# A change to a kernel

A Trainium2 kernel in raw Bass. Each change is traced through the code before it is run; then its result is given, and at the end why.

## The inputs

From the reference program:

~~~python
D_MODEL = 2048
BATCH = 1
SEQ = 512
DEPTH = 1
CHUNK = 64
N_MEM = 256
RMS_EPS = 1e-5
NEG_INF = -1e30
A_HEAD_DIM = 64
A_WIDTH = D_MODEL // 4
A_HEADS = A_WIDTH // A_HEAD_DIM
A_PREV_CHUNKS = 8
A_MAX_REL = 128
B_HEAD_DIM = 64
B_WIDTH = D_MODEL // 2
B_HEADS = B_WIDTH // B_HEAD_DIM
B_LORA_W = 64
B_LORA_A = 64
B_LORA_V = 32
B_LORA_G = 160
B_GN_EPS = 64e-5
C_HEAD_DIM = 64
C_WIDTH = D_MODEL // 4
C_HEADS = C_WIDTH // C_HEAD_DIM
C_KV_HEADS = 2
C_KV_WIDTH = C_KV_HEADS * C_HEAD_DIM
C_WINDOW = 128
C_PREV_CHUNKS = C_WINDOW // CHUNK - 1
T5_BUCKETS = 32
T5_MAX_DIST = 128
MIX_WIDTH = A_WIDTH + B_WIDTH + C_WIDTH
X_HEADS = 4
X_HEAD_DIM = 128
X_WIDTH = X_HEADS * X_HEAD_DIM
D_FF = 4 * D_MODEL
B_SHIFT_SIZES = (B_WIDTH, B_WIDTH, B_WIDTH, B_LORA_W, B_LORA_A, B_LORA_G)
B_SHIFT_WIDTH = sum(B_SHIFT_SIZES)
B_SHIFT_SPLITS = [int(i) for i in np.cumsum(B_SHIFT_SIZES)[:-1]]
B_OFF = 3 * A_WIDTH
C_OFF = B_OFF + B_SHIFT_WIDTH
~~~

The reference program's inputs, by name, type and shape:

~~~text
x: float32 [1, 512, 2048]
mem: float32 [1, 256, 2048]
norm_mix: float32 [1, 2048]
w_in: float32 [1, 2048, 5664]
w_vres_down: float32 [0, 2048, 32]
w_out: float32 [1, 2048, 2048]
a_rel_bias: float32 [1, 257, 8]
rwkv_mu: float32 [1, 3360]
rwkv_mu_vres: float32 [0, 32]
rwkv_w0: float32 [1, 1024]
rwkv_w_up: float32 [1, 64, 1024]
rwkv_a0: float32 [1, 1024]
rwkv_a_up: float32 [1, 64, 1024]
rwkv_v0: float32 [0, 1024]
rwkv_v_up: float32 [0, 32, 1024]
rwkv_g_up: float32 [1, 160, 1024]
rwkv_k_k: float32 [1, 1024]
rwkv_k_a: float32 [1, 1024]
rwkv_r_k: float32 [1, 16, 64]
rwkv_ln_w: float32 [1, 1024]
rwkv_ln_b: float32 [1, 1024]
c_sinks: float32 [1, 8]
t5_bias: float32 [32, 8]
norm_x: float32 [1, 2048]
norm_mem: float32 [1, 2048]
x_wq: float32 [1, 2048, 512]
x_wk: float32 [1, 2048, 512]
x_wv: float32 [1, 2048, 512]
x_wo: float32 [1, 512, 2048]
norm_mlp: float32 [1, 2048]
mlp_w1: float32 [1, 2048, 8192]
mlp_w2: float32 [1, 8192, 2048]
norm_final: float32 [2048]
~~~

## The kernel

This version passes the check below. Parts that the changes do not touch are left out, as marked.

~~~python
from contextlib import ExitStack
import numpy as np
import concourse.bass as bass
from concourse import mybir
F32 = mybir.dt.float32
F32R = mybir.dt.float32r
ALU = mybir.AluOpType
ACT = mybir.ActivationFunctionType
P = 128
SEQ, D, N_MEM, D_FF = 512, 2048, 256, 8192
TT = SEQ // P
KT = D // P
L = 64
NC = SEQ // L
PAIRS = 8
# ... lines 16 to 35 left out
RMS_EPS, GN_EPS = 1e-5, 64e-5
# ... lines 37 to 44 left out
B = 32
def hybrid_layer(nc, x, x_turned, mem_turned, gains, w_lora, w_pairs, w_rest, w_down, pair_prm, fin_prm, gup_tail, lora_mu,
                 a_line, c_line, sinks, norm_final, out):
    top = ExitStack()
    with top:
        def alloc(stack):
            return lambda name, shape, dt=F32: stack.enter_context(nc.sbuf_tensor(name, shape, dt))
        def sem(name):
            return top.enter_context(nc.semaphore(name))
        sb = alloc(top)
# ... lines 55 to 67 left out
        scr_y = nc.dram_tensor("scr_y", (PAIRS, P, SEQ), F32).ap()
        scr_qkv = nc.dram_tensor("scr_qkv", (QKV // 3, 3, P, SEQ), F32).ap()
        lay1, lay2, lay3 = ExitStack(), ExitStack(), ExitStack()
        s1 = alloc(lay1)
        x_t = s1("x_t", [P, KT, SEQ])
        x_sq = s1("x_sq", [P, 4, SEQ])
        x_sum = s1("x_sum", [P, SEQ])
        lay1.close()
# ... lines 76 to 87 stand in the diff
        aT, b_tok, k_tok, v_tok = two("a_dec"), two("b_tok"), two("k_tok"), two("v_tok")
        makT, mrbT = two("makT"), two("mrbT")
        rms_row, ones = s2("rms_row", [P, SEQ]), s2("ones", [P, P])
        mrkT, invT = two("mrkT"), two("invT")
        g_pad = s2("g_pad", [P, NC, L + 1])
        g_last = s2("g_last", [P, 2, NC])
        z_s, u_s = s2("z_s", [P, L]), s2("u_s", [P, L])
        st_s, st_g = s2("state", [P, 2, L]), s2("state_decayed", [P, L])
        prm, prm2 = s2("prm", [P, N_PRM + P]), s2("prm2", [P, 3])
        fprm, gup2 = s2("fprm", [P, 2 + P]), s2("gup2", [P, P])
# ... lines 98 to 108 stand in the diff
        bonv = [bonus_v[:, i, :] for i in range(3)]
        m128 = bonus_v[:, :, :].rearrange("p a b -> p (a b)")[:, 0:10 * P].rearrange("p (i n) -> p i n", n=P)
        lay2.close()
        s3 = alloc(lay3)
        h = s3("h", [P, TT, D])
        m_tmp = ExitStack()
        s5 = alloc(m_tmp)
        sum_hi = s5("sum_hi", [P, 7, 2, SEQ // 2], F32R)
        raw_tmp = ExitStack()
        sums = alloc(raw_tmp)("sums", [P, 7, 2, SEQ // 2])
        raw_tmp.close()
        sum_lo = s5("sum_lo", [P, 7, 2, SEQ // 2], F32R)
# ... lines 121 to 125 left out
        m_tmp.close()
# ... lines 127 to 134 left out
        x_tmp = ExitStack()
        s4 = alloc(x_tmp)
# ... lines 137 to 143 left out
        x_tmp.close()
        s6 = alloc(lay3)
# ... lines 146 to 150 left out
        relu_t = s6("relu_t", [P, 2, SEQ])
        inv_row = diag[:, :, :].rearrange("p a b -> p (a b)")
        lay3.close()
        s = {n: sem(n) for n in """
            rq_ready sq_ready sum_ready row_mm row_mean row_root row_ready in_done memt_in gain_in prm_in fprm_in lmu_in consts ones_set zeroed pool_step
            ssq_act ms_ready rms_sqrt tr_mm norm_hi norm_lo
            w_hi_done w_split w_used in_evac lora_shift lora_act
            small_prm shifted zw_mm za_mm zw_ev za_ev sq_k ss_mm ss_max ss_sqrt cum_ready g_ready bon_in bon_mm bon_ev
# ... lines 159 to 165 stand in the diff
            f_done r_done raw_done s_ready mh_done ml_done
            t_ready op_hi op_split op_used op_evac squares_done last_done last_root
            out_ready out_scaled out_stored
            """.split()}
        xt_in = [sem(f"xt_in{u}") for u in range(UNITS)]
        w_landed = [sem(f"w_landed{i}") for i in range(RAW)]
        b_landed = [sem(f"b_landed{i}") for i in range(4)]
        def part(c):
            return slice(c * L, (c + 1) * L)
        HALF = (slice(0, L), slice(L, P))
        T_PER_PAIR, X_PER_PAIR = len(LEVELS) + 1, len(LEVELS)
        def block_rows(k):
            return slice(k * B, (k + 1) * B)
        def block_cols(c, k):
            return slice(c * L + k % 2 * B, c * L + (k % 2 + 1) * B)
        def packed(c):
            return slice(c * B, (c + 1) * B)
        def chunks(buf):
            return buf[:, :].rearrange("p (c t) -> p c t", c=NC)
        def bank(b):
            return ps[:, b, :]
        def in_bank(g, m):
            return bank(m if g else 4 + m)
        def falling(v):
            return v[:, ::-1]
        def over_chunks(m):
            return m.rearrange("p (o t) -> p o t", o=1).to_broadcast([P, NC, m.shape[-1]])
        def packed_chunks(v):
            return v.rearrange("p (c t) -> p c t", c=NC)
# ... lines 195 to 341 left out
        def _(pool):
            steps = [0]
            def step(ins):
                steps[0] += 1
                ins.then_inc(s["pool_step"], 1)
                pool.wait_ge(s["pool_step"], steps[0])
            step(nc.gpsimd.memset(ones[:, :], 1.0))
            pool.sem_inc(s["ones_set"], 1)
            step(nc.gpsimd.memset(ident[:, :], 0.0))
            step(nc.gpsimd.affine_select(out=ident[:, :], in_=ident[:, :], compare_op=ALU.not_equal, fill=1.0,
# ... lines 352 to 357 left out
            for i, (cmp, base) in enumerate(((ALU.is_gt, 0), (ALU.is_ge, 0))):
                step(nc.gpsimd.memset(m128[:, i, :], 1.0))
                step(nc.gpsimd.affine_select(out=m128[:, i, :], in_=m128[:, i, :], compare_op=cmp, fill=0.0,
                                             base=base, pattern=[[1, P]], channel_multiplier=-1))
            def level(dst, b):
                step(nc.gpsimd.memset(dst, 0.0))
                v = dst.rearrange("p (n t) -> p n t", t=2 * b)
                step(nc.gpsimd.memset(v[:, :, 0:b], 1.0))
                step(nc.gpsimd.affine_select(out=v, in_=v, compare_op=ALU.is_ge, fill=0.0, base=-b,
                                             pattern=[[-2 * b, P // (2 * b)], [0, 2 * b]], channel_multiplier=1))
                step(nc.gpsimd.affine_select(out=v, in_=v, compare_op=ALU.is_ge, fill=0.0, base=2 * b - 1,
                                             pattern=[[2 * b, P // (2 * b)], [0, 2 * b]], channel_multiplier=-1))
            level(m128[:, 2, :], 1)
            for i, b in enumerate(LEVELS):
                level(m128[:, 3 + i, :], b)
            for dst, src in ((mk_up, 0), (mk_upi, 1)):
                for hf in HALF:
                    step(nc.gpsimd.tensor_copy(dst[hf, :], m128[hf, src, hf]))
            for k in range(4):
                rows = block_rows(k)
                step(nc.gpsimd.tensor_copy(eye_b[rows, :], ident[rows, rows]))
                step(nc.gpsimd.tensor_copy(mk_1[rows, :], m128[rows, 2, rows]))
                for i in range(len(LEVELS)):
                    step(nc.gpsimd.tensor_copy(mk_lev[rows, i, :], m128[rows, 3 + i, rows]))
            for hf in HALF:
# ... lines 383 to 392 stand in the diff
                step(nc.gpsimd.memset(invT[i][:, :], 0.0))
            for i in range(3):
                step(nc.gpsimd.memset(pad[i][:, 0:1], 0.0))
            step(nc.gpsimd.memset(g_pad[:, :, 0:1], 1.0))
            pool.sem_inc(s["consts"], 1)
            for g in range(G_C, G_IN):
                (q, elem), _, (f, fin) = stages(g)
                if elem and q < PAIRS - 1:
                    pool.wait_ge(s["bon_ev"], q + 1)
                    pool.dma_start(prm[:, :], pair_prm[q + 1]).then_inc(s["prm_in"], 16)
                if g == G_IN - 2:
                    pool.wait_ge(s["y_mm"], PAIRS)
                    pool.dma_start(h[:, 2:4, :].rearrange("p t (u n) -> p (t u) n", n=2 * N_MEM),
                                   mem_turned.rearrange("u p n -> p u n")).then_inc(s["memt_in"], 16)
                if fin:
                    pool.wait_ge(s["rstd_ready"], f + 1)
                    step(nc.gpsimd.tensor_tensor(yc[:, :], yc[:, :], ysq[:, :], ALU.mult))
                    pool.wait_ge(s["fprm_in"], 32 * (f + 1))
                    step(nc.gpsimd.tensor_scalar(yc[:, :], yc[:, :], col(fprm, 0), col(fprm, 1), ALU.mult, ALU.add))
                    step(nc.gpsimd.tensor_tensor(yc[:, :], yc[:, :], bonv[f % 3][:, :], ALU.add))
                    pool.wait_ge(s["gate_ev"], f + 1)
                    nc.gpsimd.tensor_tensor(yc[:, :], yc[:, :], gs[:, :], ALU.mult).then_inc(s["y_fin"], 1)
                    pool.wait_ge(s["y_fin"], f + 1)
                    pool.dma_start(scr_y[f], yc[:, :]).then_inc(s["y_stored"], 16)
# ... lines 417 to 470 left out
        def _(act):
# ... lines 472 to 484 left out
            def square_sum(t, j, src, junk):
                nc.scalar.activation(junk, src, ACT.Square, accum_out=ssq[:, t, j:j + 1])
                act.drain()
# ... lines 488 to 491 left out
            def load_tables(func):
                nc.scalar.activation(tiny[:, :], ident[:, 0:1], func)
                act.drain()
# ... lines 495 to 505 left out
            def squared(j, kt, dst, src):
                if kt >= 4:
                    act.wait_ge(s["sum_ready"], KT * j + kt - 3)
                nc.scalar.activation(dst[:, kt % 4, :], src[:, kt, :], ACT.Square).then_inc(s["sq_ready"], 1)
# ... lines 510 to 512 left out
            def turned_hi(k, nb, gidx, tile):
                for kt in range(4 * nb, 4 * nb + 4):
                    act.wait_ge(s["tr_mm"], KT * (k - 2) + kt + 1)
                    copy(tile(kt), bank(turn_bank(k, kt)), scale=gain[:, gidx, kt:kt + 1]).then_inc(s["norm_hi"], 1)
# ... lines 517 to 527 left out
            def position(p, g):
                (q, elem), _, (f, fin) = stages(g)
                par = q % 2
                if g == G_IN - 1 and p == 8:
                    act.wait_ge(s["memt_in"], 16)
                    act.wait_ge(s["y_stored"], 16 * PAIRS)
# ... lines 534 to 536 left out
                if p == 0 and elem:
                    act.wait_ge(s["small_prm"], q + 1)
                    act.wait_ge(s["zw_mm"], q + 1)
                    nc.scalar.activation(sg[:, :], bank(4), ACT.Tanh, scale=0.5,
                                         bias=col(prm2, HALF_W0)).then_inc(s["zw_ev"], 1)
                    act.wait_ge(s["za_mm"], q + 1)
                    nc.scalar.activation(aa[:, :], bank(5), ACT.Tanh, scale=0.5,
                                         bias=col(prm2, HALF_A0)).then_inc(s["za_ev"], 1)
                if p == 2 and elem:
                    act.wait_ge(s["shifted"], q + 1)
                    nc.scalar.activation(pad[0][:, 1:1 + SEQ], kk_[:, :], ACT.Square,
                                         scale=col(prm, K_K)).then_inc(s["sq_k"], 1)
                if p == 3 and fin:
# ... lines 550 to 555 stand in the diff
                    copy(v_tok[par][:, :], bank(3)).then_inc(s["vtok_ev"], 1)
                if p == 4 and elem:
                    act.wait_ge(s["cum_ready"], q + 1)
                    nc.scalar.activation(g_pad[:, :, 1:1 + L], chunks(cs), ACT.Exp, scale=-LOGW).then_inc(s["g_ready"], 1)
                    nc.scalar.activation(g_inv[:, :], cs[:, :], ACT.Exp, scale=LOGW).then_inc(s["g_ready"], 1)
                if p == 5 and fin:
                    act.wait_ge(s["gate_mm"], f + 1)
                    copy(gs[:, :], bank(5)).then_inc(s["gate_ev"], 1)
                if p == 6 and elem:
                    act.wait_ge(s["ss_max"], q + 1)
                    nc.scalar.activation(pad[1][:, 1:1 + SEQ], pad[1][:, 1:1 + SEQ], ACT.Sqrt).then_inc(s["ss_sqrt"], 1)
                if p == 7 and fin:
                    act.wait_ge(s["var_eps"], f + 1)
                    nc.scalar.activation(ysq[:, :], ysq[:, :], ACT.Sqrt).then_inc(s["var_sqrt"], 1)
                if p == 7 and elem:
                    load_tables(ACT.Exp)
                if p == 9 and elem:
                    act.wait_ge(s["ktok_mm"], q + 1)
                    copy(k_tok[par][:, :], bank(3)).then_inc(s["ktok_ev"], 1)
                if p == 13 and elem:
                    act.wait_ge(s["btok_mm"], q + 1)
                    copy(b_tok[par][:, :], bank(3)).then_inc(s["btok_ev"], 1)
                if p == 22 and elem:
                    act.wait_ge(s["turned"], T_PER_PAIR * (q + 1))
                    for k in range(4):
                        rows, first = block_rows(k), k % 2 * B
                        copy(chunks(invT[par])[rows, :, first:first + B], packed_chunks(inv_b[:, :])[rows])
                if p == 23 and elem:
                    act.wait_ge(s["xT_mm"], q + 1)
                    for k in (0, 2):
                        rows = block_rows(k)
                        last = copy(chunks(invT[par])[rows, :, B:L], packed_chunks(ps[:, 3, 0:NC * B])[rows])
                    last.then_inc(s["xT_ev"], 1)
            for g in range(G_IN):
                _, (c, chain), (f, fin) = stages(g)
                if fin:
                    act.wait_ge(s["y_mm"], f + 1)
                    if f:
                        act.wait_ge(s["y_stored"], 16 * f)
                    copy(yc[:, :], bank(7)).then_inc(s["y_ev"], 1)
                for u in range(UNITS):
# ... lines 597 to 606 left out
                    if g == 1 and u == 0:
                        act.wait_ge(s["lora_shift"], 1)
                        nc.scalar.activation(lora[0:L, 0, :], lora[0:L, 0, :], ACT.Tanh).then_inc(s["lora_act"], 1)
                        nc.scalar.activation(lora[:, 1:3, :], lora[:, 1:3, :], ACT.Tanh, scale=0.5).then_inc(s["lora_act"], 1)
                    if chain:
                        act.wait_ge(s["z_mm"], NC * c + u + 1)
                        copy(z_s[:, :], ps[:, 6, 0:L]).then_inc(s["z_ev"], 1)
                    position(3 * u, g)
                    if chain:
                        act.wait_ge(s["u_mm"], NC * c + u + 1)
                        copy(u_s[:, :], ps[:, 6, L:2 * L]).then_inc(s["u_ev"], 1)
# ... lines 618 to 635 left out
            def att_step(st):
# ... lines 637 to 642 left out
                if n >= 0 and n % 4 == 3:
                    t = n // 4
                    act.wait_ge(s["o_mm"], n + 1)
                    copy(act_hi[:, t if t < 4 else t + 8, :], bank(7)).then_inc(s["o_hi"], 1)
# ... lines 647 to 676 left out
            for kb in range(2):
                act.wait_ge(s["xvt_mm"], kb + 1)
                copy(xv_tok[:, kb, :], bank(6)).then_inc(s["xvt_ev"], 1)
            for st in range(16 + 3):
# ... lines 681 to 695 left out
                if n >= 0 and n % 4 == 3:
                    act.wait_ge(s["xo_mm"], n + 1)
                    copy(mid_hi[:, n // 4, :], bank(4 + (n // 4) % 2)).then_inc(s["xo_hi"], 1)
# ... lines 699 to 716 left out
            def mid_squares(c, last=False):
                def square_hi(a):
                    nc.scalar.activation(quarter(sum_hi, a), quarter(sums, a), ACT.Square).then_inc(s["mh_done"], 1)
                def square(a):
                    nc.scalar.activation(quarter(sums, a), quarter(sums, a), ACT.Square).then_inc(s["raw_done"], 1)
# ... lines 722 to 783 left out
        def _(dve):
            V = nc.vector
            def lo(n, slot, dst, high):
                dve.wait_ge(s["w_hi_done"], n + 1)
                V.tensor_tensor(dst, w_raw[:, slot, 0:dst.shape[-1]], high.bitcast(F32),
                                ALU.subtract).then_inc(s["w_split"], 1)
# ... lines 790 to 795 left out
            def square_sum(t, j, src, junk):
                V.tensor_tensor_reduce(out=junk, in0=src, in1=src, scale=1.0, scalar=0.0,
                                       op0=ALU.mult, op1=ALU.add, accum_out=ssq[:, t, j:j + 1])
                dve.drain()
            def inverse_rms(k, tiles, parts):
                dve.wait_ge(s["ssq_act"], k - 1)
                V.tensor_reduce(rms[:, 0:tiles], ssq[:, 0:tiles, 0:parts], axis=mybir.AxisListType.X, op=ALU.add)
                dve.drain()
                V.tensor_scalar(rms[:, 0:tiles], rms[:, 0:tiles], 1.0 / D, RMS_EPS, ALU.mult, ALU.add).then_inc(s["ms_ready"], 1)
                dve.wait_ge(s["rms_sqrt"], k - 1)
                V.reciprocal(rms[:, 0:tiles], rms[:, 4:4 + tiles])
                dve.drain()
            def summed(j, kt, total, sq):
# ... lines 809 to 811 left out
                else:
                    dve.wait_ge(s["sum_ready"], KT * j + kt)
                    V.tensor_tensor(total, total, sq[:, kt % 4, :], ALU.add).then_inc(s["sum_ready"], 1)
            def row_mean(j, row, b, n):
                dve.wait_ge(s["row_mm"], j + 1)
                V.tensor_scalar(row, ps[:, b, 0:n], 1.0 / D, RMS_EPS, ALU.mult, ALU.add).then_inc(s["row_mean"], 1)
# ... lines 818 to 820 left out
            def gained_lo(k, kt, gidx, dst_hi, dst_lo, src):
                dve.wait_ge(s["norm_hi"], KT * k + kt + 1)
                V.scalar_tensor_tensor(dst_lo[:, kt, :], src[:, kt, :], gain[:, gidx, kt:kt + 1],
                                       dst_hi[:, kt, :].bitcast(F32), ALU.mult, ALU.subtract).then_inc(s["norm_lo"], 1)
# ... lines 825 to 828 left out
            def turned_lo(k, nb, gidx, tile_hi, tile_lo):
                for kt in range(4 * nb, 4 * nb + 4):
                    dve.wait_ge(s["norm_hi"], KT * k + kt + 1)
                    V.scalar_tensor_tensor(tile_lo(kt), bank(turn_bank(k, kt)), gain[:, gidx, kt:kt + 1],
                                           tile_hi(kt).bitcast(F32), ALU.mult, ALU.subtract).then_inc(s["norm_lo"], 1)
# ... lines 834 to 842 left out
            T1, T2 = pad[0][:, 1:1 + SEQ], pad[1][:, 1:1 + SEQ]
            ka_col, rk_col, kk_col = col(prm, K_A), col(prm, R_K), col(prm, K_K)
            def masked(dst, b, m):
                return V.tensor_tensor(chunks(dst), ps[:, b, :].rearrange("p (c t) -> p c t", c=NC),
# ... lines 847 to 849 left out
            def turn_inverse(q):
                if q:
                    dve.wait_ge(s["xT_ev"], q)
                dve.drain()
                V.transpose(inv_b[:, :], inv[:, :]).then_inc(s["turned"], 1)
            def position(p, g):
                (q, elem), _, (f, fin) = stages(g)
                par = q % 2
                if g == G_IN - 1 and p == 8:
                    dve.wait_ge(s["memt_in"], 16)
                    dve.wait_ge(s["y_stored"], 16 * PAIRS)
# ... lines 861 to 863 left out
                if p == 0 and elem:
                    dve.wait_ge(s["prm_in"], 16 * (q + 1))
                    V.tensor_scalar(prm2[:, 0:2], prm[:, W0:W0 + 2], 0.5, None, ALU.mult)
                    V.tensor_scalar(prm2[:, 2:3], ka_col, -1.0, 1.0, ALU.mult, ALU.add).then_inc(s["small_prm"], 1)
                    dve.wait_ge(s["in_evac"], 3 * (q + G_PAIR + 1))
                    for dst, src in zip((rr, kk_, vv), pad):
                        V.tensor_tensor(dst[:, :], src[:, 0:SEQ], src[:, 1:1 + SEQ], ALU.subtract)
                if p == 1 and elem:
                    dve.drain()
                    for i, (dst, src) in enumerate(zip((rr, kk_, vv), pad)):
                        last = V.scalar_tensor_tensor(dst[:, :], dst[:, :], col(prm, MU_R + i), src[:, 1:1 + SEQ],
                                                      ALU.mult, ALU.add)
                    last.then_inc(s["shifted"], 1)
                if p == 2 and elem:
                    dve.wait_ge(s["zw_ev"], q + 1)
                    V.tensor_scalar(sg[:, :], sg[:, :], 0.5, 0.5, ALU.mult, ALU.add)
                    dve.wait_ge(s["za_ev"], q + 1)
                    V.tensor_scalar(aa[:, :], aa[:, :], 0.5, 0.5, ALU.mult, ALU.add)
                if p == 3 and elem:
# ... lines 883 to 905 stand in the diff
                if p == 8 and elem:
                    V.reciprocal(T2[:, SEQ // 2:], T2[:, SEQ // 2:])
                    dve.drain()
                    V.scalar_tensor_tensor(kkn[:, :], kk_[:, :], kk_col, T2, ALU.mult, ALU.mult)
                if p == 8 and elem:
                    dve.drain()
                    V.scalar_tensor_tensor(chunks(aT[par]), chunks(kkn), -1.0, g_pad[:, :, 0:L],
                                           ALU.mult, ALU.mult).then_inc(s["ab_ready"], 1)
                if p == 9 and elem:
                    V.tensor_tensor(aa[:, :], aa[:, :], kkn[:, :], ALU.mult)
                if p == 10 and elem:
                    dve.drain()
                    V.tensor_tensor(aa[:, :], aa[:, :], g_inv[:, :], ALU.mult).then_inc(s["bt_ready"], 1)
                if p == 10 and elem:
                    dve.wait_ge(s["bon_mm"], q + 1)
                    if q >= 3:
                        dve.wait_ge(s["y_fin"], q - 2)
                    V.tensor_tensor(bonv[q % 3][:, :], bank(5), vv[:, :], ALU.mult).then_inc(s["bon_ev"], 1)
# ... lines 924 to 928 left out
                if p == 12 and elem:
                    dve.wait_ge(s["mabT_mm"], q + 1)
                    masked(m_abT, 5, mk_up[:, :])
                    V.tensor_tensor(packed_chunks(inv[:, :]), packed_chunks(ps[:, 4, 0:NC * B]), over_chunks(mk_1[:, :]),
                                    ALU.mult)
                if p == 13 and elem:
                    dve.drain()
                    V.tensor_tensor(packed_chunks(inv[:, :]), packed_chunks(inv[:, :]), over_chunks(eye_b[:, :]),
                                    ALU.add).then_inc(s["inv_init"], 1)
                    turn_inverse(q)
                if p == 13 and fin:
                    dve.wait_ge(s["var_sqrt"], f + 1)
                    V.reciprocal(ysq[:, :], ysq[:, :]).then_inc(s["rstd_ready"], 1)
                if p >= 14 and p % 2 == 0 and elem:
                    lv = (p - 14) // 2
                    dve.wait_ge(s["t_mm"], T_PER_PAIR * q + lv + 1)
                    if lv < len(LEVELS):
                        V.tensor_tensor(packed_chunks(t_lev[:, :]), packed_chunks(ps[:, 4, 0:NC * B]),
                                        over_chunks(mk_lev[:, lv, :]), ALU.mult).then_inc(s["t_ev"], 1)
                    else:
                        V.tensor_copy(t_lev[:, :], ps[:, 4, 0:NC * B]).then_inc(s["t_ev"], 1)
# ... lines 950 to 952 left out
                if p >= 15 and p % 2 == 1 and elem:
                    lv = (p - 15) // 2
                    if lv < len(LEVELS):
                        dve.wait_ge(s["x_mm"], X_PER_PAIR * q + lv + 1)
                        V.tensor_tensor(inv[:, :], inv[:, :], ps[:, 5, 0:NC * B], ALU.add).then_inc(s["x_ev"], 1)
# ... lines 958 to 976 left out
            for g in range(G_IN):
                _, (c, chain), _ = stages(g)
                for u in range(UNITS):
# ... lines 980 to 990 left out
                    if g == 1 and u == 0:
# ... lines 992 to 998 left out
                        dve.drain()
# ... lines 1000 to 1003 left out
                    if g == 1 and u == 1:
                        dve.wait_ge(s["lora_act"], 2)
                        V.tensor_scalar(lora[:, 1:3, :], lora[:, 1:3, :], 0.5, 0.5, ALU.mult,
                                        ALU.add).then_inc(s["lora_act"], 1)
                    if chain and u:
                        dve.drain()
                        V.tensor_scalar(st_g[:, :], st_s[:, u % 2, :], g_last[:, c % 2, u:u + 1], None, ALU.mult)
                    for third in range(3):
                        if chain and third == 2 and u < NC - 1:
                            dve.wait_ge(s["s_mm"], (NC - 1) * c + u + 1)
                            dst, gl = st_s[:, (u + 1) % 2, :], g_last[:, c % 2, u:u + 1]
                            if u == 0:
                                V.tensor_scalar(dst, ps[:, 6, 2 * L:3 * L], gl, None, ALU.mult).then_inc(s["s_ev"], 1)
                            else:
                                dve.drain()
                                V.scalar_tensor_tensor(dst, ps[:, 6, 2 * L:3 * L], gl, st_g[:, :],
                                                       ALU.mult, ALU.add).then_inc(s["s_ev"], 1)
# ... lines 1021 to 1025 left out
            def att_divide(n, half):
                kind, keys, j = unit_of(n)[0], unit_of(n)[4], slot_of(n, half)
                dve.wait_ge(s["p_exp"], 2 * n + half + 1)
                if kind == "C":
                    V.tensor_tensor(att_c[:, j, 2:3], att_c[:, j, 2:3], att_c[:, j, 3:4], ALU.add)
                    dve.drain()
                V.reciprocal(att_c[:, j, 0:1], att_c[:, j, 2:3])
                dve.drain()
                V.tensor_scalar(att_p[:, j, 0:keys], att_p[:, j, 0:keys], att_c[:, j, 0:1], None,
                                ALU.mult).then_inc(s["p_ready"], 1)
            def att_max(n, half):
# ... lines 1037 to 1042 left out
                V.tensor_tensor_reduce(out=att_p[:, j, 0:keys], in0=ps[:, 4 + half, 0:keys],
                                       in1=falling(bias_of(hd)[:, 0:keys]), scale=1.0, scalar=-3e38,
                                       op0=ALU.add, op1=ALU.max, accum_out=att_c[:, j, 0:1]).then_inc(s["sc_max"], 1)
# ... lines 1046 to 1059 left out
            def att_out_lo(st):
                n = st - 1
                if n >= 0 and n % 4 == 3:
# ... lines 1063 to 1065 left out
                    V.tensor_tensor(act_lo[:, mt, :], bank(7), act_hi[:, mt, :].bitcast(F32),
                                    ALU.subtract).then_inc(s["o_lo"], 1)
            def add_set(units, par, nb, seams=None):
                if seams is None:
                    dve.wait_ge(s["w_used"], units)
                for t in range(TT):
# ... lines 1072 to 1076 left out
                    V.tensor_tensor(dst, dst, bank(4 * par + t), ALU.add).then_inc(s["bank_evac"], 1)
# ... lines 1078 to 1087 left out
            for g in range(G_XK, G_XQ):
                for u in range(UNITS):
# ... lines 1090 to 1102 left out
                    if 4 <= v < 4 + PAIRS:
                        dve.wait_ge(s["y_hi"], v - 3)
                        V.tensor_tensor(act_lo[:, v, :], y_in[:, v - 4, :], act_hi[:, v, :].bitcast(F32),
                                        ALU.subtract).then_inc(s["y_lo"], 1)
# ... lines 1107 to 1126 left out
            for st in range(16 + 3):
# ... lines 1128 to 1139 left out
                if 0 <= n < 16:
                    dve.wait_ge(s["xp_exp"], n + 1)
                    V.reciprocal(x_c[:, n % 4, 0:1], x_c[:, n % 4, 2:3])
                    dve.drain()
# ... lines 1144 to 1146 left out
                if n >= 0 and n % 4 == 3:
                    dve.wait_ge(s["xo_hi"], n // 4 + 1)
                    V.tensor_tensor(mid_lo[:, n // 4, :], bank(4 + (n // 4) % 2), mid_hi[:, n // 4, :].bitcast(F32),
                                    ALU.subtract).then_inc(s["xo_lo"], 1)
# ... lines 1151 to 1158 left out
            def op_lo(c, n):
                dve.wait_ge(s["op_hi"], 14 * c + n + 1)
                V.tensor_tensor(b_lo[:, n % 2, :], b_raw[:, product(n)[1], :], b_hi[:, n % 2, :].bitcast(F32),
                                ALU.subtract).then_inc(s["op_split"], 1)
            def combine(dst, a, b):
                V.tensor_tensor(b_raw[:, dst, :], b_raw[:, a, :], b_raw[:, b, :], ALU.subtract).then_inc(s["t_ready"], 1)
# ... lines 1165 to 1189 left out
            def op_add(c, n):
# ... lines 1191 to 1194 left out
                for t in range(2):
                    dst = h[:, 2 * i + t, cols]
                    V.tensor_tensor(dst, dst, bank(2 * SET_OF[n] + t), ALU.add).then_inc(s["op_evac"], 1)
# ... lines 1198 to 1205 left out
            def sum_low(c, a, high, sums_read):
                dve.wait_ge(s["mh_done"], 7 * c + high)
# ... lines 1208 to 1211 left out
                V.tensor_tensor(quarter(*low_of(a)), quarter(sums, a), quarter(sum_hi, a).bitcast(F32),
                                ALU.subtract).then_inc(s["ml_done"], 1)
# ... lines 1214 to 1250 left out
            for u in range(UNITS):
# ... lines 1252 to 1259 left out
                if u == 5:
                    dve.wait_ge(s["row_mm"], 3)
                    V.tensor_copy(inv_row, bank(0)).then_inc(s["op_evac"], 2)
# ... lines 1263 to 1284 left out
            def finish(t):
# ... lines 1286 to 1288 left out
                dve.drain()
                V.tensor_scalar(rms[:, one], rms[:, one], 1.0 / D, RMS_EPS, ALU.mult, ALU.add).then_inc(s["ms_ready"], 1)
                dve.wait_ge(s["rms_sqrt"], t + 3)
                V.reciprocal(rms[:, one], rms[:, 4 + t:5 + t]).then_inc(s["last_root"], 1)
                dve.drain()
                V.scalar_tensor_tensor(h[:, t, cols], h[:, t, cols], rms[:, one], gain_out[:, cols],
                                       ALU.mult, ALU.mult).then_inc(s["out_ready"], 1)
            for t in range(TT):
                dve.wait_ge(s["last_done"], t + 1)
                dst = h[:, t, 3 * 512:]
                V.tensor_tensor(dst, dst, bank(4 * ((S_MLP + 3) % 2) + t), ALU.add).then_inc(s["bank_evac"], 1)
# ... lines 1300 to 1303 left out
        def _(pe):
            mm = nc.tensor.matmul
            def split_mm(dst, a_hi, a_lo, b_hi, b_lo, start, stop, again=False):
                mm(dst, a_hi, b_hi, start=start, stop=False, skip_group_check=again)
                mm(dst, a_hi, b_lo, start=False, stop=False, skip_group_check=again)
                return mm(dst, a_lo, b_hi, start=False, stop=stop, skip_group_check=again)
            def row_of_sums(j, total, b, n):
                pe.wait_ge(s["ones_set"], 1)
                pe.wait_ge(s["sum_ready"], KT * (j + 1))
                mm(ps[:, b, 0:n], ones[:, :], total, start=True, stop=True).then_inc(s["row_mm"], 1)
# ... lines 1314 to 1319 left out
            def both(dst, lhsT, rhs, start, stop):
                for hf in HALF:
                    last = mm(dst[hf], lhsT[hf], rhs[hf], start=start, stop=stop)
                return last
            def grams(b, lhsT, rhs):
                for c in range(NC):
                    last = both(ps[:, b, part(c)], lhsT[:, part(c)], rhs[:, part(c)], True, True)
                return last
            def to_tokens(b, src, turner=eye2):
                for c in range(NC):
                    last = both(ps[:, b, part(c)], src[:, part(c)], turner, True, True)
                return last
            def diagonal_grams(b, lhsT, rhs):
                for c in range(NC):
                    for k in (0, 2, 1, 3):
                        hf, cols = HALF[k // 2], block_cols(c, k)
                        last = mm(ps[block_rows(k), b, packed(c)], lhsT[hf, cols], rhs[hf, cols], start=True, stop=True)
                return last
            def level_t(b):
                for c in range(NC):
                    for k in range(4):
                        rows = block_rows(k)
                        last = mm(ps[rows, b, packed(c)], m_abT[rows, block_cols(c, k)], inv[rows, packed(c)],
                                  start=True, stop=True)
                return last
            def level_x(b):
                for c in range(NC):
                    for k in range(4):
                        rows = block_rows(k)
                        last = mm(ps[rows, b, packed(c)], inv_b[rows, packed(c)], t_lev[rows, packed(c)],
                                  start=True, stop=True)
                return last
            def corner_t(b):
                for c in range(NC):
                    for k in (0, 2):
                        last = mm(ps[block_rows(k + 1), b, packed(c)], m_abT[block_rows(k), block_cols(c, k + 1)],
                                  inv[block_rows(k), packed(c)], start=True, stop=True)
                return last
            def corner_x(b):
                for c in range(NC):
                    for k in (0, 2):
                        rows = block_rows(k + 1)
                        last = mm(ps[block_rows(k), b, packed(c)], t_lev[rows, packed(c)], inv_b[rows, packed(c)],
# ... lines 1363 to 1368 stand in the diff
                if g == 0 and p == 21:
                    row_of_sums(0, x_sum[:, :], 3, SEQ)
                if p == 0 and elem:
                    pe.wait_ge(s["prm_in"], 16 * (q + 1))
                    pe.wait_ge(s["lora_act"], 3)
                    if q:
                        pe.wait_ge(s["t_ev"], T_PER_PAIR * q)
                        pe.wait_ge(s["x_ev"], X_PER_PAIR * q)
                    mm(bank(4), prm[0:L, N_PRM:], lora[0:L, 0, :], start=True, stop=True).then_inc(s["zw_mm"], 1)
                    mm(bank(5), prm[L:P, N_PRM:], lora[L:P, 0, :], start=True, stop=True).then_inc(s["za_mm"], 1)
                if p == 3 and elem:
                    pe.wait_ge(s["shifted"], q + 1)
                    if q:
                        pe.wait_ge(s["xT_ev"], q)
                    to_tokens(3, vv, cen2).then_inc(s["vtok_mm"], 1)
                if p == 4 and elem:
# ... lines 1385 to 1398 stand in the diff
                if p == 8 and elem:
                    pe.wait_ge(s["bon_in"], q + 1)
# ... lines 1401 to 1407 stand in the diff
                    if fin:
                        pe.wait_ge(s["var_eps"], f + 1)
                    to_tokens(3, kk_dec).then_inc(s["ktok_mm"], 1)
                if p == 10 and elem:
                    pe.wait_ge(s["ab_ready"], q + 1)
                    pe.wait_ge(s["ss_max"], q + 1)
                    grams(4, kk_dec, aT[par]).then_inc(s["mak_mm"], 1)
                if p == 11 and elem:
                    pe.wait_ge(s["bon_ev"], q + 1)
                    grams(5, kk_dec, rT[par]).then_inc(s["mrk_mm"], 1)
# ... lines 1418 to 1447 left out
            def chain_z(c, u):
                par = c % 2
                dst = ps[:, 6, 0:L]
                if u:
                    pe.wait_ge(s["s_ev"], (NC - 1) * c + u)
# ... lines 1453 to 1455 left out
                last.then_inc(s["z_mm"], 1)
            def chain_u(c, u):
# ... lines 1458 to 1460 left out
                pe.wait_ge(s["z_ev"], NC * c + u + 1)
                both(ps[:, 6, L:2 * L], invT[par][:, part(u)], z_s, True, True).then_inc(s["u_mm"], 1)
            def chain_sy(c, u):
                par = c % 2
                pe.wait_ge(s["u_ev"], NC * c + u + 1)
                if u < NC - 1:
                    both(ps[:, 6, 2 * L:3 * L], b_tok[par][:, part(u)], u_s, True, False)
                    both(ps[:, 6, 2 * L:3 * L], k_tok[par][:, part(u)], v_tok[par][:, part(u)], False, True).then_inc(s["s_mm"], 1)
                if u == 0 and c:
                    pe.wait_ge(s["y_ev"], c)
# ... lines 1471 to 1475 left out
                if u == NC - 1:
                    last.then_inc(s["y_mm"], 1)
# ... lines 1478 to 1674 left out
            def up_unit(c, u, opening=False):
# ... lines 1676 to 1684 left out
                for i, (k, m) in enumerate(combos):
# ... lines 1686 to 1688 left out
                    if opening and u == 4 and i == 0:
# ... lines 1690 to 1692 left out
                        mm(bank(0), one_t[:, :], inv_row, start=True, stop=True).then_inc(s["row_mm"], 1)
# ... lines 1694 to 1703 left out
            def down_op(c, n):
# ... lines 1705 to 1709 left out
                low, slot = low_of(a)
# ... lines 1711 to 1726 left out
            def whole_product(u, t, k):
                kt, i, tp = 2 * (u % 2) + k, t // 2, slice(t % 2 * P, (t % 2 + 1) * P)
                a = kt // 2 + 2 * i
                low, slot = low_of(a)
# ... lines 1731 to 1762 left out
def kernel(x, mem, norm_mix, w_in, w_vres_down, w_out, a_rel_bias, rwkv_mu, rwkv_mu_vres, rwkv_w0, rwkv_w_up, rwkv_a0,
# ... lines 1764 to 1808 left out
    fin = np.stack([arr(rwkv_ln_w)[0].reshape(PAIRS, P), arr(rwkv_ln_b)[0].reshape(PAIRS, P)], axis=2)
# ... lines 1810 to 1832 left out
~~~

## The check

Each version is built for the chip and then run in the instruction-level simulator with its race detector on. The run must end, and the outputs must be finite and agree with the reference within bounds. A version can fail by a data race, a semaphore race, a deadlock, NaN or inf, wrong values, a read of memory that it has not written, or a refusal by the build. The simulator fills memory that was never written with NaN and refuses most reads of bytes that still belong to an earlier tile.

## Change 1, to the kernel above

~~~diff
--- before.py
+++ after.py
@@ -76,12 +76,17 @@
         s2 = alloc(lay2)
         rr, kk_, vv = s2("r_s", [P, SEQ]), s2("k_s", [P, SEQ]), s2("v_s", [P, SEQ])
         sg, aa, cs = s2("sig_w", [P, SEQ]), s2("a_gate", [P, SEQ]), s2("cum_sig", [P, SEQ])
-        g_inv = s2("g_inv", [P, SEQ])
-        kkn, kp, kk_dec = s2("kk_norm", [P, SEQ]), s2("k_mod", [P, SEQ]), s2("k_dec", [P, SEQ])
+        var_tmp = ExitStack()
+        s_var = alloc(var_tmp)
+        y2_hi, y2_lo = (s_var(n, [P, SEQ], F32R) for n in ("y_sq_hi", "y_sq_lo"))
+        var_tmp.close()
+        kkn, kk_dec = s2("kk_norm", [P, SEQ]), s2("k_dec", [P, SEQ])
+        g_inv, kp = s2("g_inv", [P, SEQ]), s2("k_mod", [P, SEQ])
         m_abT = s2("m_abT", [P, SEQ])
         inv, inv_b, t_lev = (s2(n, [P, NC * B]) for n in ("inv", "inv_turned", "t_level"))
-        s2("gap_a", [P, 3 * NC * B])
-        spare, r_first, ysq, gs = s2("spare", [P, SEQ]), s2("r_dec0", [P, SEQ]), s2("y_sq", [P, SEQ]), s2("gate", [P, SEQ])
+        sq_hi, sq_lo = s2("sq_hi", [P, SEQ], F32R), s2("sq_lo", [P, SEQ], F32R)
+        s2("gap_a", [P, NC * B])
+        r_first, ysq, gs = s2("r_dec0", [P, SEQ]), s2("y_sq", [P, SEQ]), s2("gate", [P, SEQ])
         two = lambda name: [s2(f"{name}{i}", [P, SEQ]) for i in range(2)]
         yc, r_second = s2("y_cent", [P, SEQ]), s2("r_dec1", [P, SEQ])
         rT = [r_first, r_second]
@@ -98,11 +103,12 @@
         lora = s2("lora", [P, 3, SEQ])
         lmu = s2("lora_mu", [P, 3])
         rm = s2("restart", [P, SEQ])
-        eye2, ones2, mean2 = s2("eye2", [P, L]), s2("ones2", [P, P]), s2("mean2", [P, P])
+        eye2, ones2, mean_r = s2("eye2", [P, L]), s2("ones2", [P, P]), s2("mean_r", [P, P], F32R)
         mk_up, mk_upi = s2("mk_up", [P, L]), s2("mk_upi", [P, L])
         mk_1, eye_b = s2("mk_1", [P, B]), s2("eye_b", [P, B])
         mk_lev = s2("mk_lev", [P, len(LEVELS), B])
-        s2("gap_b", [P, 5 * L])
+        ones_r = s2("ones_r", [P, P], F32R)
+        s2("gap_b", [P, 5 * L - P])
         pad = [s2(f"pad{i}", [P, 1 + SEQ]) for i in range(3)]
         bonus_v = s2("bonus_v", [P, 3, SEQ])
         cen2 = s2("cen2", [P, L])
@@ -159,7 +165,7 @@
             vtok_mm vtok_ev ktok_mm ktok_ev btok_mm btok_ev ab_ready kt_ready bt_ready
             mak_mm mak_ev mrk_mm mrk_ev mrb_mm mrb_ev mabT_mm inv_init turned
             t_mm t_ev x_mm x_ev xT_mm xT_ev
-            z_mm z_ev u_mm u_ev s_mm s_ev y_mm y_ev ysq_ready var_mm var_eps var_sqrt rstd_ready gate_mm gate_ev y_fin y_stored
+            z_mm z_ev u_mm u_ev s_mm s_ev y_mm y_ev ysq_ready var_split var_mm var_eps var_sqrt rstd_ready gate_mm gate_ev y_fin y_stored
             qkv_stored v_in y_landed y_hi y_lo vt_mm vt_ev qk_in bias_in bias_ready sink_in
             sc_mm sc_max sc_neg p_exp p_ready seam pT_mm pT_ev o_mm o_hi o_lo
             h_in gout_in bank_evac xs_mm xs_max xs_neg xp_exp xp_ready xpT_mm xpT_ev xo_mm xo_hi xo_lo xvt_mm xvt_ev
@@ -383,10 +389,12 @@
                 step(nc.gpsimd.tensor_copy(eye2[hf, :], ident[hf, hf]))
             step(nc.gpsimd.tensor_scalar(cen2[:, :], eye2[:, :], -1.0 / L, None, ALU.add))
             step(nc.gpsimd.memset(ones2[:, :], 0.0))
-            step(nc.gpsimd.memset(mean2[:, :], 0.0))
+            step(nc.gpsimd.memset(m128[:, 7, :], 0.0))
             for hf in HALF:
                 step(nc.gpsimd.memset(ones2[hf, hf], 1.0))
-                step(nc.gpsimd.memset(mean2[hf, hf], 1.0 / L))
+                step(nc.gpsimd.memset(m128[hf, 7, hf], 1.0 / L))
+            step(nc.gpsimd.tensor_copy(ones_r[:, :], ones2[:, :]))
+            step(nc.gpsimd.tensor_copy(mean_r[:, :], m128[:, 7, :]))
             step(nc.gpsimd.memset(rm[:, :], 1.0))
             step(nc.gpsimd.memset(chunks(rm)[:, :, 0:1], 0.0))
             for i in range(2):
@@ -550,6 +558,7 @@
                     if f:
                         act.wait_ge(s["y_fin"], f)
                     act.wait_ge(s["y_ev"], f + 1)
+                    nc.scalar.activation(y2_hi[:, :], yc[:, :], ACT.Square)
                     nc.scalar.activation(ysq[:, :], yc[:, :], ACT.Square).then_inc(s["ysq_ready"], 1)
                 if p == 3 and elem:
                     act.wait_ge(s["vtok_mm"], q + 1)
@@ -883,23 +892,30 @@
                     dve.drain()
                     V.tensor_tensor_scan(cs[:, :], rm[:, :], sg[:, :], 0.0, ALU.mult, ALU.add).then_inc(s["cum_ready"], 1)
                     V.tensor_scalar(kp[:, :], aa[:, :], ka_col, prm2[:, 2:3], ALU.mult, ALU.add)
+                if p == 4 and fin:
+                    dve.wait_ge(s["ysq_ready"], f + 1)
+                    V.tensor_tensor(y2_lo[:, :], ysq[:, :], y2_hi[:, :].bitcast(F32),
+                                    ALU.subtract).then_inc(s["var_split"], 1)
                 if p == 5 and elem:
                     dve.wait_ge(s["ss_mm"], q + 1)
                     V.tensor_scalar(T2, bank(4), 1e-24, None, ALU.max).then_inc(s["ss_max"], 1)
-                if p == 5 and fin:
-                    dve.wait_ge(s["var_mm"], f + 1)
-                    V.tensor_scalar(ysq[:, :], bank(3), GN_EPS, None, ALU.add).then_inc(s["var_eps"], 1)
                 if p == 5 and elem:
                     dve.drain()
                     V.tensor_tensor(kp[:, :], kp[:, :], kk_[:, :], ALU.mult)
                 if p == 6 and elem:
                     dve.drain()
-                    V.scalar_tensor_tensor(T1, rr[:, :], rk_col, kp[:, :], ALU.mult, ALU.mult).then_inc(s["bon_in"], 1)
+                    V.scalar_tensor_tensor(sq_hi[:, :], rr[:, :], rk_col, kp[:, :], ALU.mult, ALU.mult)
+                    V.scalar_tensor_tensor(T1, rr[:, :], rk_col, kp[:, :], ALU.mult, ALU.mult)
                 if p == 6 and elem:
                     dve.wait_ge(s["g_ready"], 2 * (q + 1))
                     V.tensor_tensor(kk_dec[:, :], kp[:, :], g_inv[:, :], ALU.mult).then_inc(s["kt_ready"], 1)
                     V.tensor_tensor(chunks(rT[par]), chunks(rr), g_pad[:, :, 1:1 + L], ALU.mult)
                     V.tensor_copy(g_last[:, par, :], g_pad[:, :, L:L + 1].rearrange("p c o -> p (c o)"))
+                    dve.drain()
+                    V.tensor_tensor(sq_lo[:, :], T1, sq_hi[:, :].bitcast(F32), ALU.subtract).then_inc(s["bon_in"], 1)
+                if p == 6 and fin:
+                    dve.wait_ge(s["var_mm"], f + 1)
+                    V.tensor_scalar(ysq[:, :], bank(3), GN_EPS, None, ALU.add).then_inc(s["var_eps"], 1)
                 if p == 7 and elem:
                     dve.wait_ge(s["ss_sqrt"], q + 1)
                     V.reciprocal(T2[:, 0:SEQ // 2], T2[:, 0:SEQ // 2])
@@ -1363,6 +1379,9 @@
                                   start=True, stop=True)
                 return last
             T1 = pad[0][:, 1:1 + SEQ]
+            def sums_of_split(b, weights, high, low):
+                mm(bank(b), weights[:, :], high[:, :], start=True, stop=False)
+                return mm(bank(b), weights[:, :], low[:, :], start=False, stop=True)
             def position(p, g):
                 (q, elem), _, (f, fin) = stages(g)
                 par = q % 2
@@ -1385,14 +1404,16 @@
                     pe.wait_ge(s["sq_k"], q + 1)
                     pe.wait_ge(s["zw_ev"], q + 1)
                     mm(bank(4), ones2[:, :], T1, start=True, stop=True).then_inc(s["ss_mm"], 1)
-                if p == 5 and fin:
-                    pe.wait_ge(s["ysq_ready"], f + 1)
+                if p == 6 and fin:
+                    pe.wait_ge(s["var_split"], f + 1)
                     if elem:
                         pe.wait_ge(s["vtok_ev"], q + 1)
-                        pe.wait_ge(s["za_ev"], q + 1)
                     else:
                         pe.wait_ge(s["xT_ev"], PAIRS)
-                    mm(bank(3), mean2[:, :], ysq[:, :], start=True, stop=True).then_inc(s["var_mm"], 1)
+                    sums_of_split(3, mean_r, y2_hi, y2_lo).then_inc(s["var_mm"], 1)
+                if p == 5 and fin:
+                    if elem:
+                        pe.wait_ge(s["za_ev"], q + 1)
                     pe.wait_ge(s["fprm_in"], 32 * (f + 1))
                     mm(bank(5), fprm[:, 2:2 + P], lora[:, 1, :], start=True, stop=False)
                     mm(bank(5), gup2[96:P, :], lora[96:P, 2, :], start=False, stop=True).then_inc(s["gate_mm"], 1)
@@ -1401,7 +1422,7 @@
                     if fin:
                         pe.wait_ge(s["gate_ev"], f + 1)
                     pe.wait_ge(s["za_ev"], q + 1)
-                    mm(bank(5), ones2[:, :], T1, start=True, stop=True).then_inc(s["bon_mm"], 1)
+                    sums_of_split(5, ones_r, sq_hi, sq_lo).then_inc(s["bon_mm"], 1)
                 if p == 9 and elem:
                     pe.wait_ge(s["kt_ready"], q + 1)
                     pe.wait_ge(s["vtok_ev"], q + 1)
~~~

### Trace

1. The hunks in order.
   - Allocation: `y2_hi` and `y2_lo` (F32R) are taken and released in `var_tmp`. After that come `kkn`, `kk_dec`, `g_inv`, `kp`. `spare` goes, `sq_hi`/`sq_lo` come in, and `gap_a` shrinks.
   - Constants: `mean2` becomes `mean_r` (F32R), `ones_r` is new, `gap_b` shrinks.
   - Semaphores: `var_split` is new.
   - Pool: the mean matrix is built in `m128[:, 7, :]`, then two copies fill `ones_r` and `mean_r`.
   - ACT p 3: a second Square writes `y2_hi`.
   - DVE: `y2_lo` at p 4; `var_eps` moves from p 5 to p 6; `sq_hi`, T1 and `sq_lo` at p 6.
   - PE: `sums_of_split` is added. Variance moves to p 6 on bank 3, the gate matmul stays at p 5 on bank 5, and the bonus sum at p 8 uses bank 5.

2. Layout sizes. NC*B = 256 elements. Old: 768 (`gap_a`) + 512 (`spare`) = 1280. New: 512 + 512 + 256 = 1280, so `r_first` keeps its place. Old `gap_b` is 320; new is 128 + 192 = 320. The four buffers `g_inv`, `kkn`, `kp`, `kk_dec` are only permuted. There is no growth.

3. What shares bytes? `var_tmp.close()` releases `y_sq_hi` and `y_sq_lo`, and the next two allocations are `kkn` and `kk_dec`, all `[P, SEQ]` of 4 bytes. The first pair therefore sits at offsets +0 and +2048 bytes per partition, and so does the second. `y2_hi` is `kkn`; `y2_lo` is `kk_dec`.

4. Constants on Pool. T_PER_PAIR = len(LEVELS)+1, and the even positions 14 to 22 give lv 0 to 4, so there are four levels in m128 slots 3 to 6. Slot 7 is free, inside 10. Each `step` waits for its own completion. `ones_r` and `mean_r` are copied from 0, 1.0 and 1/64, exact in any rounded format, before `consts` is raised. These operands are written under their F32R names by an engine allowed to write SBUF. This closes.

5. `y2_hi` against `kkn`, first from the previous pair. Does ACT at p 3 of group g overwrite `kkn` while DVE of g-1 still reads it at p 8 and p 9? ACT at p 22 of g-1 waited for `turned` at T_PER_PAIR*(q+1). DVE raises that after p 21 or later, on a strict FIFO engine whose later increment follows those reads with several waits between. Closed. Next, DVE writes `kkn` at p 8 of group g. Before that, at p 6, it executes `dve.wait_ge(s["var_mm"], f + 1)`, which follows PE's read of `y2_hi`. Closed for `kkn`.

6. `y2_lo` against the old `kk_dec`. DVE writes `y2_lo` at p 4 of g. PE reads `kk_dec` at p 9, 10 and 11 of g-1, and DVE at p 12 of g-1 waited for `mabT_mm`. The mabT matmul lines are left out. `t_mm` and `x_mm` waits follow too, and the Trainium skill states that MATMULs start and complete in program order. Nothing suspicious on the printed lines.

7. `y2_lo` against the new `kk_dec`. Take a group with both `elem` and `fin`, for example f = 0 with its later pair q. DVE order, all printed:
   - p 4: wait `ysq_ready` >= 1, write `y2_lo`, raise `var_split` to 1.
   - p 5: wait `ss_mm`, raise `ss_max`, write `kp`.
   - p 6 elem: write `sq_hi` and T1; wait `g_ready` >= 2(q+1); then `V.tensor_tensor(kk_dec[:, :], kp[:, :], g_inv[:, :], ALU.mult)`.
   - p 6 fin, after it: `dve.wait_ge(s["var_mm"], f + 1)`.

   PE at p 6: wait `var_split` >= 1 and `vtok_ev` >= q+1, then `mm(bank(b), weights, high)` and `mm(bank(b), weights, low)`, with `low` = `y2_lo`.

8. Does any wait put PE's read before DVE's write? `ss_mm` is raised by PE at an earlier position, with T1 squared. `g_ready` comes from ACT at p 4, which waits only for `cum_ready` (DVE p 3) there. On the printed lines ACT's earlier waits for PE in the group are for `zw_mm`, `za_mm`, `vtok_mm`, `y_mm`, and the chain's `z_mm`/`u_mm` at u = 0 and 1; DVE's chain wait at u = 1 is for `s_mm` of unit 1. Positions 3u to 3u+2 belong to unit u, so p 6 opens unit 2 and these matmuls belong to unit 1 or earlier. PE's outer loop is left out, but nothing printed makes such an increment follow the variance product. The first increment that does is `var_mm`, and DVE waits for it only after writing `kk_dec`.

9. The converse order is absent too: PE does not wait for `kt_ready` before p 9. So the write of `kk_dec` and the read of `y2_lo` are unordered in both directions. Groups with both stages recur for several f. If DVE wins, the low part of the squares becomes `k * g_inv`, and the variance is wrong as well.

10. Other places. Bonus: `sq_hi` of q-1 was read before `bon_mm`, for which DVE waited at p 10. T1's earlier reader, the `ss_mm` matmul, was awaited at p 5. `dve.drain()` precedes the `sq_lo` subtraction. `bon_in` is raised on that last instruction, and PE waits for it at p 8.

11. Banks. Bank 3: `vtok_ev` before the variance product, `var_eps` before ktok at p 9. Bank 5: the gate waits for `za_ev` when `elem`, and the bonus waits for `gate_ev`. `ysq` is overwritten at DVE p 6 after DVE's own read at p 4 and is no longer read by PE. These close.

12. Cycle check: ACT p 3 -> DVE p 4 -> PE p 6 -> DVE p 6 -> ACT p 7. PE p 3 to 5 need only earlier positions. No cycle appears.

13. Weighing: the one fault is the shared bytes of `y2_lo` and `kk_dec`, with the guarding wait placed after the write. The race detector meets it in the first group that has both stages, before any output can be compared. Wrong values would be a later form of the same fault. The forecast is a data race in SBUF.

Verdict before the run: it fails with a data race (chance of passing: 5 in 100).

### Result

The version failed with a data race.

~~~text
RaceCondition: Single-core race (core 0)
WRITE(k_dec) without proper synchronization with prior op READ(y_sq_lo) which is PE instruction #1962, but this WRITE is only synchronized with PE instructions through #1956.
Prior Instruction I-12770 :  PE Matmult out=[dt.float32@ps_set+1536:[[4096, 128], [1, 512]]] in=[dt.float32r@y_sq_lo_set:[[512, 128], [1, 512]], dt.float32r@mean_r_set:[[128, 128], [1, 128]]] start_tensor_calc=False stop_tensor_calc=True tile_size=(128, 128) tile_position=(0, 0)  update:S[var_mm]++1
Current Instruction I-5886 : DVE TensorTensor wait:S[g_ready]>=6 out=[dt.float32@k_dec_set:[[512, 128], [1, 512]]] in=[dt.float32@k_mod_set:[[512, 128], [1, 512]], dt.float32@g_inv_set:[[512, 128], [1, 512]]] op=AluOpType.mult  update:S[kt_ready]++1
~~~

## Trying a fix

Steps 7 to 9 found it: Matmult #1962 reads `y_sq_lo`, while DVE I-5886, which waits for `g_ready` >= 6 (q = 2), writes `k_dec` over the same bytes, synchronized with PE only through #1956. The wait for `var_mm` must precede that write whenever the group also has `fin`.

~~~diff
--- before.py
+++ after.py
@@ -909,4 +909,6 @@
                 if p == 6 and elem:
                     dve.wait_ge(s["g_ready"], 2 * (q + 1))
+                    if fin:
+                        dve.wait_ge(s["var_mm"], f + 1)
                     V.tensor_tensor(kk_dec[:, :], kp[:, :], g_inv[:, :], ALU.mult).then_inc(s["kt_ready"], 1)
                     V.tensor_tensor(chunks(rT[par]), chunks(rr), g_pad[:, :, 1:1 + L], ALU.mult)
~~~

`var_mm` is raised by the second variance product, so the wait orders both PE reads before the `kk_dec` write. The wait only moves ahead of `kt_ready` and `bon_in`, which PE needs at p 9 and p 8, after the product at p 6, so no cycle appears on printed lines. `kkn` is written later still, at p 8. The remaining risk is a second fault behind the first, in left-out uses of the moved buffers or in the accuracy of the split. Chance of passing: 88 in 100.

The patched version passed the check.

The run confirms that the wait placed before the `kk_dec` write cures the race and that the build and the outputs hold; the patched version was not run on a chip. It gives up the overlap of DVE's `kk_dec`, `rT`, `g_last` and `sq_lo` work with the variance product in groups that have both stages. The later `var_mm` wait is then redundant there. Separate bytes for `y2_lo`, where space allows, would be another place to mend.

## Why change 1 failed

The rule comes from the checker's message and the code: a write over shared bytes has to be ordered after the last read of the earlier buffer on another engine. Before the change the variance product read `ysq`, a buffer separate from `kk_dec`, so the same write met no such reader and did not need DVE's `var_mm` wait ahead of it.

`y2_hi` over `kkn` needs no new wait, since `kkn` is written at p 8, behind the `var_mm` wait of p 6.

The Trainium skill's architecture page calls unsynchronised access to one memory by two engines a real hazard, so a chip can compute a wrong variance. Not run.

The trace in hindsight. The forecast was right. Steps 3, 7 and 8 decided it: the shared bytes, the `var_mm` wait placed after the write, and no earlier wait that follows the product. Step 13's first group with both stages is consistent with q = 2 in the message. The result confirms the missing order that step 8 inferred with PE's outer loop left out. Step 6 rested on the left-out mabT lines; the patched version keeps `y2_lo` over `kk_dec`, so its pass agrees with that step as well. The pass also agrees with steps 4, 5, 10, 11 and 12 on the constants, `y2_hi` over `kkn`, the bonus operands, the banks and the absence of a cycle. No second fault showed.

To carry over. When a temporary is laid over a buffer by closing an ExitStack, find the first write under the later name and check that some wait before it follows the temporary's last read on each other engine, and that a wait or an explicit drain follows the writing engine's own last access to the temporary, for each overlaid pair separately. In a loop, check the other direction too: the temporary's next write has to come after the last reads of the later buffer.
